# A change to a kernel

A Trainium2 kernel in raw Bass. Each change is traced through the code before it is run; then its result is given, and at the end why.

## The inputs

From the reference program:

~~~python
D_MODEL = 1024
BATCH = 1
SEQ = 256
DEPTH = 2
N_HEADS = 16
HEAD_DIM = D_MODEL // N_HEADS
ROPE_THETA = 10000.0
NORM_EPS = 1e-6
PLE_DIM = 256
N_MIXERS = 2
N_MOBA_LAYERS = (DEPTH + 1) // 2
N_NSA_LAYERS = DEPTH // 2
NEG_INF = -1e30
FORCE_SCORE = 1e30
MOBA_BLOCK = 256
MOBA_TOPK = 3
MOBA_Q_CHUNK = 16
MOBA_IN = 4 * D_MODEL
NSA_KV_GROUPS = 4
NSA_HEADS_PER_GROUP = N_HEADS // NSA_KV_GROUPS
NSA_KV_DIM = NSA_KV_GROUPS * HEAD_DIM
NSA_N_BRANCH = 3
CMP_LEN = 32
CMP_STRIDE = 16
CMP_HIDDEN = 4 * HEAD_DIM
SEL_BLOCK = 64
SEL_TOPN = 16
WINDOW = 512
NSA_Q_CHUNK = 64
NSA_IN = D_MODEL + 2 * NSA_N_BRANCH * NSA_KV_DIM + NSA_N_BRANCH * N_HEADS + D_MODEL
DEPTH_2 = 1
CHUNK = 64
MIX_WIDTH = D_MODEL
LRU_WIDTH = MIX_WIDTH // 2
LRU_BLOCKS = 8
LRU_BLOCK = LRU_WIDTH // LRU_BLOCKS
CONV_WIDTH = 4
LRU_C = 8.0
ATT_WIDTH = MIX_WIDTH - LRU_WIDTH
ATT_HEADS = 8
ATT_HEAD_DIM = ATT_WIDTH // ATT_HEADS
LEFT_CHUNKS = 8
BAND_CHUNKS = LEFT_CHUNKS + 1
REL_CLIP = 128
MEM_LEN = 256
def setup_inputs(seed=0):
    out = dict(first_inputs(seed))
    for name, value in second_inputs(seed + 1).items():
        if name != "x":
            out[name + "_2"] = value
    return out
def setup_inputs(seed=0):
    import zlib
    import numpy as np
    out = dict(_drawn_inputs(seed))
    spreads = {}
    factors = {'norm_gain': 6.655,
     'moba_q_gain': 8.0,
     'moba_k_gain': 8.0,
     'nsa_q_gain': 8.0,
     'nsa_k_gain': 8.0,
     'ple_gate_gain': 64.0,
     'gate_a_b_2': 64.0,
     'gate_x_b_2': 64.0,
     'norm_grp_a_2': 30.632,
     'norm_grp_b_2': 32.336,
     'norm_cross_2': 8.0,
     'norm_mem_2': 8.0,
     'norm_ffn_2': 28.376,
     'norm_final_2': 7.966,
     'norm_mix_2': 8.0,
     'conv_b_2': 8.0,
     'expert_u_2': 2.77}
    for name, (base, spread) in spreads.items():
        noise = np.random.default_rng([zlib.crc32(name.encode()), seed]).standard_normal(out[name].shape)
        drawn = base * np.exp(spread * noise) if base else spread * noise
        out[name] = __import__('jax').numpy.asarray(drawn.astype(out[name].dtype))
    for name, factor in factors.items():
        out[name] = (out[name] * factor).astype(out[name].dtype)
    return out
~~~

## The kernel

This version passes the check below. Parts that the changes do not touch are left out, as marked.

~~~python
import numpy as np
import concourse.bass as bass
from concourse import mybir
from contextlib import ExitStack
FP32 = mybir.dt.float32
F32R = mybir.dt.float32r
U32 = mybir.dt.uint32
ALU = mybir.AluOpType
ACT = mybir.ActivationFunctionType
AX = mybir.AxisListType
P = 128
T = 256
TT = T // P
D = 1024
KT = D // P
# ... lines 16 to 21 left out
UNIT = KT * UC
RING = 4
NCMP, CMP_LEN, CMP_STRIDE = 15, 32, 16
N_KEYS = 128
# ... lines 26 to 37 stand in the diff
          + ["ple1"] * 2 + ["mix_in"] * 5 + ["mix_out"] * 2 + ["mem_k"] * 2 + ["mem_v"] * 2 + ["mem_q"] * 2
          + ["mem_o"] * 2 + ["query"] * 4)
NCHUNK = len(STREAM)
CMP_AT = STREAM.index("cmp") - 2
# ... lines 42 to 44 left out
POOL_UNITS = [2 * RUN.index(s) + 1 for s in ("moba_out", "nsa_out", "mix_out", "mem_o")]
# ... lines 46 to 61 left out
    at, out = 0, {}
# ... lines 63 to 73 left out
def build(nc, x_d, mem_d, keep_d, tab_d, sml_d, frt_d, final_d, w_d, sk_d, ex_d, out_d):
    ctx = ExitStack()
    with ctx:
        def sb(name, shape, dt=FP32):
            return ctx.enter_context(nc.sbuf_tensor(name, shape, dt))
        def sem(name):
            return ctx.enter_context(nc.semaphore(name))
        ghi = sb("ghi", [P, 2, T], F32R)
        glo = sb("glo", [P, 2, T], F32R)
        arena = sb("arena", [P, N_KEYS * T])
        raw = sb("raw", [P, 2, UNIT])
        whi = sb("whi", [P, 2, UNIT], F32R)
        wlo = sb("wlo", [P, 2, UNIT], F32R)
        hT2 = sb("hT2", [P, 2, KT, T], F32R)
        hThi, hTlo = hT2[:, 0], hT2[:, 1]
        keep = sb("keep", [P, NKEEP])
        xw = sb("xw", [P, TT * D])
        sc8 = sb("sc8", [P, 200])
        gact = sb("gact", [P, 2, T])
# ... lines 93 to 100 stand in the diff
        R = arena[:, base:base + 8192]
        rows = R.rearrange("p (t n) -> p t n", t=TT)
        QT = arena[:, base + 8192:base + 10240].rearrange("p (b t) -> p b t", t=T)
        KTb = arena[:, base + 10240:base + 12288].rearrange("p (b t) -> p b t", t=T)
        OR = arena[:, base + 12288:base + 14336].rearrange("p (t n) -> p t n", t=TT)
        S = arena[:, base + 14336:base + 16384]
        at_tab = base + 16384
        tab = arena[:, at_tab:at_tab + NTAB]
# ... lines 109 to 147 left out
        bank = [ctx.enter_context(nc.psum_tensor(f"bank{i}", [P, 512], FP32)) for i in range(8)]
# ... lines 149 to 159 left out
        uhi_ready, ulo_ready, vhi_ready, vlo_ready, ghi_ready, glo_ready = (
            sem(n) for n in ("uhi_ready", "ulo_ready", "vhi_ready", "vlo_ready", "ghi_ready", "glo_ready"))
        iota_ready = sem("iota_ready")
        hotA, hotB, hotC, x_kept = sem("hotA"), sem("hotB"), sem("hotC"), sem("x_kept")
        ex_loaded = [sem(f"ex_loaded{i}") for i in range(XRING)]
        proj_done, takenA, takenV = sem("proj_done"), sem("takenA"), sem("takenV")
        rows_ready, tr_done, tr_taken = sem("rows_ready"), sem("tr_done"), sem("tr_taken")
# ... lines 167 to 183 left out
        sc_done, top_ready, g_exp = sem("sc_done"), sem("top_ready"), sem("g_exp")
        half_done, half_out = sem("half_done"), sem("half_out")
        head_half = sem("head_half")
# ... lines 187 to 193 stand in the diff
        mean_eps, last_root = sem("mean_eps"), sem("last_root")
        final_halved = sem("final_halved")
        vchain, achain = sem("vchain"), sem("achain")
# ... lines 197 to 203 left out
        def group(jobs, out, gates=None):
            return dict(jobs=jobs, out=out, gates=gates)
# ... lines 206 to 244 left out
        def groups_mem():
            for h0 in range(0, MEM_HEADS, 2):
                for t in range(TT):
                    jobs = [dict(q=[QT[:, 2 * h + k, P * t:P * t + P] for k in range(2)],
                                 k=[KTb[:, 2 * h + k, :] for k in range(2)], nk=T, mask=tb("zeros"),
                                 scale=MEM_HD ** -0.5,
# ... lines 251 to 310 left out
        low2, high2 = ([bank[i + j][:, :].rearrange("p (b t) -> p b t", b=2) for j in range(2)] for i in (4, 6))
        la = R[:, 5152:6176].rearrange("p (b t) -> p b t", b=4)
        lb = R[:, 6176:7200].rearrange("p (b t) -> p b t", b=4)
# ... lines 314 to 321 stand in the diff
        cand = KTb.rearrange("p b t -> p (b t)")[:, 0:PH * 64].rearrange("p (h n) -> p h n", h=PH)
        I16ps, iota16ps, KPS = bank[4][:, 0:256], bank[4][:, 256:272], bank[4][:, 272:400]
# ... lines 324 to 402 left out
        def tr_base(name):
            i = NAMES.index(name)
            return sum(len(g) for _, g, _ in TR[:i]), sum(r for _, _, r in TR[:i])
        def tr_all(name):
            return tr_base(name)[0] + len(TR[NAMES.index(name)][1])
# ... lines 408 to 417 stand in the diff
            return (i - 2) // XRING + 1
        vslots = [w for i in range(4) for w in [(i % 2, D if i >= 2 else 0)]]
# ... lines 420 to 426 stand in the diff
            sp_.dma_start(keep[:, :], keep_d).then_inc(keep_loaded, 16)
            for t in range(TT):
                sp_.dma_start(x[:, t], x_d[:, t]).then_inc(x_loaded[t], 16)
            sp_.dma_start(sml[:, 0:n_gains], sml_d[:, 0:n_gains]).then_inc(gains_loaded, 16)
            def load(u):
                if u >= RING:
                    if u - RING in SPLIT_UNITS:
                        sp_.wait_ge(lo_ready, split_before(u - RING) + 1)
                    else:
                        sp_.wait_ge(proj_done, u - RING + 1)
# ... lines 437 to 441 left out
                else:
                    sp_.dma_start(slots[u % RING], w_d[2 * c + u % 2]).then_inc(w_loaded[u % RING], 16)
            for u in range(RING):
                load(u)
            sp_.dma_start(sml[:, n_gains:NSML], sml_d[:, n_gains:NSML]).then_inc(sml_loaded, 16)
            sp_.dma_start(tab, tab_d).then_inc(turn_loaded, 16)
            for u in range(RING, 2 * NCHUNK):
                if u == RING + 4:
                    sp_.dma_start(frt, frt_d).then_inc(frt_loaded, 16)
                if u == 2 * first_of("mem_k"):
                    sp_.wait_ge(y_ready, 1)
                    sp_.dma_start(MEM, mem_d).then_inc(mem_loaded, 16)
                if u == 2 * first_of("query"):
# ... lines 455 to 476 stand in the diff
                sp_.wait_ge(vlo_ready, i - XRING - 1)
                sp_.dma_start(xslots[ex_slot(i)], ex_d[i]).then_inc(ex_loaded[ex_slot(i)], 16)
            with sp_.Fori(1, (NL - 2) // XBODY) as g:
                for j in range(XBODY):
# ... lines 481 to 489 stand in the diff
            for t in range(TT):
                for h in range(2):
                    sp_.wait_ge(out_ready, 2 * t + h + 1)
# ... lines 493 to 506 stand in the diff
            with engine.Fori(1, (NL - 2) // XBODY) as g:
                for i in range(2, 2 + XBODY):
                    iteration(i, lambda s_, n, by=XBODY: engine.wait_ge(s_, g * by + n), g)
        @block.tensor
        def _(pe):
            mm = nc.tensor.matmul
            def transposes(name, some=slice(None)):
                groups, signals = tr_base(name)
                for i, g in list(enumerate(TR[NAMES.index(name)][1]))[some]:
                    n = groups + i
                    pe.wait_ge(rows_ready, signals + g["rows"])
                    if n >= 2:
                        pe.wait_ge(tr_taken, n - 1)
# ... lines 520 to 527 left out
                        last = nc.tensor.transpose(p["bank"][:, T * b + P * t:T * b + P * t + P],
                                                   p["src"][:, t, P * k:P * k + P], ident)
                if TT - 1 in tokens:
                    last.then_inc(piece_done, 1)
            def products(out, hi_pairs, lo_pairs, lo_wait):
                for k, (lhs, rhs) in enumerate(hi_pairs):
                    mm(out, lhs, rhs, start=(k == 0), stop=False)
                lo_wait()
                for k, (lhs, rhs) in enumerate(lo_pairs):
                    last = mm(out, lhs, rhs, start=False, stop=(k == len(lo_pairs) - 1))
                return last
            def rounded_weights(u):
                if u in POOL_UNITS:
                    pe.wait_ge(hi_pool, POOL_UNITS.index(u) + 1)
# ... lines 542 to 640 left out
            def project(c, between=None, pieces=None, inner=None):
# ... lines 642 to 649 left out
                for half in range(2):
# ... lines 651 to 669 left out
                    for i, j in order:
# ... lines 671 to 673 left out
                        for k in range(KT):
                            first, final = i == 0 and k == 0, i == 2 and k == KT - 1
# ... lines 676 to 903 left out
            def by_parts(i, between):
                c = first_of("mix_out") + i
                for half in range(2):
# ... lines 907 to 914 left out
                    def part(j, side, some=slice(None)):
# ... lines 916 to 925 left out
                    if (i, half) == (0, 0):
# ... lines 927 to 932 left out
                        part(1, 1).then_inc(proj_done, 1)
# ... lines 934 to 973 left out
            for q in range(5):
                if q < 4:
                    project(first_of("query") + q, pieces=("ffn", lambda: scaled_piece(3)) if q == 0 else None)
                if q > 0:
                    pe.wait_ge(takenA, taken_before(first_of("query") + q, "A"))
                    for t in range(TT):
                        n = 2 * (q - 1) + t
                        if n >= 2:
                            pe.wait_ge(wt_taken, n - 1)
                        for b in range(4 * q - 4, 4 * q):
                            last = mm(bank[6 + n % 2][:, P * (b % 4):P * (b % 4) + P], QP[:, b, P * t:P * t + P],
                                      subk[:, b, :], start=True, stop=True)
                        last.then_inc(sc_done, 1)
            for t in range(TT):
                for h in range(2):
# ... lines 989 to 1029 stand in the diff
                return ([(out, h[:, k, :], hT2[:, :, k, :]) for k in range(KT)],
                        [(out[:, 1], l[:, k, :], hThi[:, k, :]) for k in range(KT)])
            def out_part(j, t, final, columns=range(2)):
                b, half = v_at(j)
                for h in columns:
                    at = slice(half.start + CW * h, half.start + CW * h + CW)
                    tok = slice(P * t, P * t + P)
                    for i, (g, w) in enumerate(((ghi, whi), (ghi, wlo), (glo, whi))):
# ... lines 1038 to 1043 left out
                last.then_inc(v_done, 1)
            def iteration(i, ge, g):
                if g is None and i < 2:
# ... lines 1047 to 1052 stand in the diff
                    return
                ge(uhi_ready, i - 1)
                ge(a_gelu, i - 1)
                hi_products, lo_products = act_tile(i)
                for k, (out, lhs, rhs) in enumerate(hi_products):
                    mm(out, lhs, rhs, start=(k == 0), stop=False)
                ge(ulo_ready, i - 1)
                for k, (out, lhs, rhs) in enumerate(lo_products):
                    last = mm(out, lhs, rhs, start=False, stop=(k == KT - 1))
                last.then_inc(a_done, 1)
                if g is not None or i > 3:
# ... lines 1064 to 1070 stand in the diff
                pe.wait_ge(glo_ready, i + 1)
                out_tile(i)
            for i in (N_KEYS - 2, N_KEYS - 1):
                pe.wait_ge(vlo_ready, i - 1)
                pe.wait_ge(glo_ready, i + 1)
                if i < N_KEYS - 1:
                    out_part(i, 0, False, (0,))
            out_part(N_KEYS - 1, 0, True, (0,)).then_inc(half_done, 1)
# ... lines 1079 to 1083 left out
        def _(pool):
            G = nc.gpsimd
            QUARTERS = [slice(CW * i, CW * i + CW) for i in range(4)]
            for s, u in enumerate(SPLIT_UNITS):
                if u in POOL_UNITS:
                    pool.wait_ge(w_loaded[u % RING], 16 * (u // RING + 1))
                    pool.wait_ge(proj_done, SPLIT_UNITS[s - 2] + 1)
                    for at in QUARTERS:
                        last = G.tensor_copy(whi[:, u % 2, at], slots[u % RING][:, at])
                    last.then_inc(hi_pool, 1)
                    pool.wait_ge(hi_pool, POOL_UNITS.index(u) + 1)
                else:
                    pool.wait_ge(hi_ready, s + 1 - sum(1 for p in POOL_UNITS if p < u))
# ... lines 1097 to 1124 stand in the diff
            count = [0, 0, 0]
            def step(ins):
                count[0] += 1
                ins.then_inc(achain, 1)
                act.wait_ge(achain, count[0])
            def roots(n):
                count[1] += 1
                act.wait_ge(var_ready, count[1])
# ... lines 1133 to 1142 left out
            def split():
# ... lines 1144 to 1150 left out
                if count[2] > 2:
                    act.wait_ge(proj_done, SPLIT_UNITS[count[2] - 3] + 1)
                A(whi[:, u % 2, :], slots[u % RING], ACT.Copy).then_inc(hi_ready, 1)
# ... lines 1154 to 1156 left out
            def take(c, func=ACT.Copy, scale=1.0, split_first=True):
                if c not in ACROSS and split_first:
                    split_on(c)
                for j, dst in enumerate(destinations(c)):
# ... lines 1161 to 1164 left out
                    if c in ROPED:
# ... lines 1166 to 1168 left out
                        A(sq[n % 2][:, j, 0:ROPE_COLS[n]], src[:, 0:ROPE_COLS[n]], ACT.Square,
                          scale=scale[:, j:j + 1]).then_inc(sq_ready, 1)
# ... lines 1171 to 1174 left out
                    A(dst, src, func, scale=scale if isinstance(scale, float) else scale[:, j:j + 1]).then_inc(takenA, 1)
            def piece_hi_act(name, u):
# ... lines 1177 to 1180 left out
                if p["gain"] is None:
                    A(hThi[:, p["at"]], p["out"], ACT.Copy).then_inc(piece_hi[u], 1)
# ... lines 1183 to 1220 left out
            def attention(phase):
                jobs, n0 = PHASES[phase], FIRST_JOB[phase]
                for i in range(len(jobs) + 3):
# ... lines 1224 to 1238 left out
                    if i < len(jobs):
# ... lines 1240 to 1243 left out
                        A(Psb[n % 3][:, 0:j["nk"]], Msb[n % 3][:, 0:j["nk"]], ACT.Exp, bias=mx[:, n % 4:n % 4 + 1],
                          scale=-1.0, accum_out=sum_of(j)).then_inc(p_ready, 1)
# ... lines 1246 to 1331 left out
            def gate(g):
# ... lines 1333 to 1363 left out
            A(gsq, OR[:, 1, CW:D], ACT.Square, accum_out=ss[:, 1:2]).then_inc(ss_ready, 1)
# ... lines 1365 to 1391 left out
            def part_of_squares(part, at):
                act.wait_ge(takenV, taken_before(first_of("mem_o"), "V") + (2, 3, 4)[part])
# ... lines 1394 to 1407 left out
            for q in range(5):
                if q < 4:
                    take(first_of("query") + q)
                if q > 0:
                    for t in range(TT):
                        n = 2 * (q - 1) + t
                        act.wait_ge(sc_done, n + 1)
# ... lines 1415 to 1465 stand in the diff
                A(gact[:, i % 2, :], bank[4 + i % 2][:, 0:T], ACT.Gelu_apprx_tanh).then_inc(a_gelu, 1)
            def hi_v(i):
                b, at = v_at(i)
                A(whi[:, b, at], xslots[ex_slot(i)][:, D:2 * D], ACT.Copy).then_inc(vhi_ready, 1)
            def hi_g(i):
                A(ghi[:, i % 2, :], gact[:, i % 2, :], ACT.Copy).then_inc(ghi_ready, 1)
            def loaded(i, ge):
                ge(ex_loaded[ex_slot(i)], 16 * ex_uses(i), by=16 * XBODY // XRING)
            def finish_tile(i, ge, g):
                if g is not None or i >= 2:
                    ge(a_done, i + 1)
                    ge(glo_ready, i - 1)
                    A(gact[:, i % 2, :], bank[4 + i % 2][:, T:2 * T], ACT.Copy).then_inc(b_taken, 1)
# ... lines 1479 to 1483 left out
                if g is None and i < 2:
                    A(ghi[:, i, P:T], gact[:, i, P:T], ACT.Copy).then_inc(ghi_ready, 1)
# ... lines 1486 to 1496 left out
            def tail_hi(i):
                if i < N_KEYS:
                    act.wait_ge(ex_loaded[ex_slot(i)], 16 * ex_uses(i))
                    hi_v(i)
            act.wait_ge(a_done, 2)
            expert_loop(act, iteration)
# ... lines 1503 to 1512 stand in the diff
                for h in range(2):
                    at = ss[:, 2 * t + h:2 * t + h + 1]
                    act.wait_ge(half_done, 2 * t + h + 1)
                    step(A(ysq, bank[2 * t + h][:, :], ACT.Square, scale=D ** -0.5, accum_out=at))
# ... lines 1517 to 1520 left out
        def _(dve):
            V = nc.vector
            count = [0, 0]
            def step(ins):
                count[0] += 1
                ins.then_inc(vchain, 1)
                dve.wait_ge(vchain, count[0])
            def rsqrt(n, inv, of=ss):
# ... lines 1529 to 1532 left out
                dve.wait_ge(root_ready, count[1])
# ... lines 1534 to 1556 left out
            def take_transposed(name):
                n0 = tr_base(name)[0]
                for i, g in enumerate(TR[NAMES.index(name)][1]):
# ... lines 1560 to 1563 left out
                    if "odd" in g:
# ... lines 1565 to 1567 left out
                        V.tensor_scalar(g["odd"], src, half_of[:, 1:2], None, ALU.mult).then_inc(tr_taken, 1)
                    elif g["gain"] is None:
                        V.tensor_copy(g["out"], src).then_inc(tr_taken, 1)
# ... lines 1571 to 1625 left out
                    V.tensor_copy(hThi[:, p["at"]], p["out"]).then_inc(piece_hi[u], 1)
                else:
                    V.tensor_tensor(hThi[:, p["at"]], p["out"], p["gain"].unsqueeze(2).to_broadcast([P, 2, T]),
                                    ALU.mult).then_inc(piece_hi[u], 1)
# ... lines 1630 to 1635 left out
                    V.tensor_tensor(hTlo[:, p["at"]], p["out"], hThi[:, p["at"]], ALU.subtract).then_inc(piece_lo[u], 1)
# ... lines 1637 to 1699 left out
            def attention(phase, name=None):
# ... lines 1701 to 1712 left out
                for i in range(len(jobs) + 5):
                    first, second, third = ended(i - 3), ended(i - 4), ended(i - 5)
                    if first:
                        j, gates, factor, total, o, weighted = first
# ... lines 1717 to 1723 left out
                    if second and second[1] is not None:
                        j, gates, factor, total, o, weighted = second
# ... lines 1726 to 1738 left out
                    if first and first[1] is not None:
                        j, gates, factor, total, o, weighted = first
                        issue(V.reciprocal(factor, factor))
                    if second:
                        j, gates, factor, total, o, weighted = second
                        dve.wait_ge(o_done, n0 + i - 3)
                        V.tensor_tensor(j["group"]["out"] if gates is None else weighted, o,
                                        factor.unsqueeze(2).to_broadcast(list(o.shape)), ALU.mult).then_inc(o_taken, 1)
                    if third and third[1] is not None:
                        j, gates, factor, total, o, weighted = third
                        dve.wait_ge(o_taken, j["number"] + 1)
                        issue(V.tensor_reduce(j["group"]["out"], weighted.rearrange("p j d -> p d j"), AX.X, ALU.add))
# ... lines 1751 to 1865 left out
                V.tensor_tensor(hT[:, p["at"]], p["out"], p["gain"].unsqueeze(2).to_broadcast([P, 2, T]),
                                ALU.mult).then_inc(hT_kept, 1)
# ... lines 1868 to 2050 left out
            for n in range(8):
                q, t = n // 2, n % 2
                dve.wait_ge(wt_taken, n + 1)
                top16(*([buf[:, t, b, :] for b in range(4 * q, 4 * q + 4)] for buf in (SCR, V16, I16u)))
            V.tensor_copy(iota16ps, tb("iota16", KEEP, keep))
            for t in range(TT):
# ... lines 2057 to 2059 left out
                second = KPS.rearrange("p (h n) -> p h n", h=PH)
                if t == 1:
                    dve.wait_ge(rows_ready, tr_base("sel0")[1] + 1)
# ... lines 2063 to 2072 left out
                V.tensor_tensor(E, TS, first8.to_broadcast([P, PH, 16]), ALU.subtract).then_inc(top_ready, 1)
# ... lines 2074 to 2088 left out
                if t == 1:
                    dve.wait_ge(tr_done, tr_all("sel0"))
# ... lines 2091 to 2099 left out
                V.tensor_tensor(SEL[:, 2, :].rearrange("p (h n) -> p h n", h=PH), E,
                                first8.to_broadcast([P, PH, 16]), ALU.mult).then_inc(rows_ready, 1)
                if t == 1:
                    dve.wait_ge(x_kept, 1)
                    take_transposed("sel0")
            take_transposed("sel1")
            V.tensor_copy(iota_ps, tb("iota", KEEP, keep)).then_inc(iota_ready, 1)
# ... lines 2107 to 2123 stand in the diff
                V.tensor_tensor(wlo[:, b, at], xslots[ex_slot(i)][:, D:2 * D], whi[:, b, at],
                                ALU.subtract).then_inc(vlo_ready, 1)
            def finish_tile(i, ge, weights, g=None):
                if g is not None or i >= 2:
                    ge(b_taken, i - 1)
                    first = bank[4 + i % 2][:, 0:T]
                    V.tensor_tensor(first, first, gact[:, i % 2, :], ALU.add).then_inc(sum_ready, 1)
# ... lines 2131 to 2133 left out
                V.tensor_tensor(gact[:, i % 2, :], gact[:, i % 2, :], weights, ALU.mult).then_inc(g_ready, 1)
                ge(ghi_ready, i + 1)
                V.tensor_tensor(glo[:, i % 2, :], gact[:, i % 2, :], ghi[:, i % 2, :], ALU.subtract).then_inc(glo_ready, 1)
            rounds = arena[:, T:T + (NL - 2) * T].rearrange("p (g i t) -> p i g t", i=XBODY, t=T)
            def iteration(i, ge, g):
                if g is None and i < 2:
                    if i == 0:
                        for n in range(2):
                            V.tensor_tensor(gact[:, n, P:T], gact[:, n, P:T], Wg[:, T * n + P:T * n + T],
                                            ALU.mult).then_inc(g_ready, 1)
                    ge(ghi_ready, i + 1)
                    V.tensor_tensor(glo[:, i, P:T], gact[:, i, P:T], ghi[:, i, P:T], ALU.subtract).then_inc(glo_ready, 1)
                    return
                if g is not None or i >= 2:
                    ge(uhi_ready, i - 1)
                    V.tensor_tensor(wlo[:, i % 2, 0:D], xslots[ex_slot(i)][:, 0:D], whi[:, i % 2, 0:D],
                                    ALU.subtract).then_inc(ulo_ready, 1)
# ... lines 2151 to 2153 left out
            dve.wait_ge(a_gelu, 2)
            dve.wait_ge(wt_taken, T // 8 + 8)
            for n in range(2):
                last = V.tensor_tensor(gact[:, n, 0:P], gact[:, n, 0:P], Wg[:, T * n:T * n + P], ALU.mult)
            step(last)
            for n in range(2):
                last = V.tensor_copy(ghi[:, n, 0:P], gact[:, n, 0:P])
            step(last)
            for n in range(2):
                V.tensor_tensor(glo[:, n, 0:P], gact[:, n, 0:P], ghi[:, n, 0:P], ALU.subtract).then_inc(head_half, 1)
# ... lines 2164 to 2179 stand in the diff
            for t in range(TT):
                one, full, y, z = var[:, t:t + 1], var[:, 4 + t:5 + t], tmp[:, t:t + 1], tmp[:, 4 + t:5 + t]
                inv = rinv[:, t:t + 1]
# ... lines 2183 to 2199 left out
        to, at = (kept, KEEP[name]) if name in KEEP else (tab, TAB[name])
# ... lines 2201 to 2296 left out
~~~

## The check

Each version is built for the chip and then run in the instruction-level simulator with its race detector on. The run must end, and the outputs must be finite and agree with the reference within bounds. A version can fail by a data race, a semaphore race, a deadlock, NaN or inf, wrong values, a read of memory that it has not written, or a refusal by the build. The simulator fills memory that was never written with NaN and refuses most reads of bytes that still belong to an earlier tile. The race detector takes semaphore waits and drains, with what follows from them, as order. Queue order serves between TensorE's matmuls and transposes, except in the row-tile case below; on another engine it does not order a compute instruction's write after an earlier compute instruction's read, whatever the distance. It also counts as data races, when nothing orders them, two engines on one PSUM bank and 32-partition quadrant, reads included; two matmuls from different row tiles of one tiling mode into one bank and quadrant; and two Pool instructions in which different Q7 cores both read or both write the same 16 partitions, the cores being counted from each operand's start partition. A wait on an engine's compute instruction covers its earlier compute instructions. Most reads of SBUF or PSUM bytes last written under another tensor's name are refused, padding included.

## Change 1, to the kernel above

~~~diff
--- before.py
+++ after.py
@@ -26,12 +26,24 @@
 PH = 8
 XRING = 3
 XBODY = 6
-NL = 2 + XBODY * 16
+NL = 2 + XBODY * 13
 NA = N_KEYS - NL
 E_AT = (12, 23)
 ACT_GATES = 2
 SEL0_AT = 19
-SEL1_AT = 28
+SEL1_AT = 27
+G0 = 29
+GROUPS_W = T // 8
+G1 = G0 + GROUPS_W // 2
+HEAD = [(NA + 2 * tile + part, tile, part) for tile in range(2) for part in range(2)]
+RAW_OF = [i % 4 if i < G0 - 5 else i % 3 for i in range(NA)] + [0, 1, 2, 0]
+SPLIT_OF = [i % 4 if i < G0 - 5 else i % 3 for i in range(NA)] + [0, 1, 2, 3]
+LAST_OF_FOUR = G0 - 6
+def before(ring, i):
+    earlier = [j for j in range(i) if ring[j] == ring[i]]
+    return earlier[-1] if earlier else None
+def pair_of(i):
+    return range(2 * (i - G0), 2 * (i - G0) + 2) if G0 <= i < G1 else range(0)
 SCALE = HD ** -0.5
 MEM_HEADS, MEM_HD = 4, 256
 STREAM = (["moba_in"] * 8 + ["moba_out"] * 2 + ["ple0"] * 2 + ["nsa_in"] * 7 + ["cmp"] * 2 + ["nsa_out"] * 2
@@ -93,8 +105,11 @@
         x = xw[:, :].rearrange("p (t n) -> p t n", t=TT)
         idxT = xw[:, 0:3 * T].rearrange("p (s t) -> p s t", s=3)
         gates = idxT[:, 2, :].rearrange("p (g j) -> p g j", j=8)
-        first_hot = [raw[:, i // 2, D * (i % 2):D * (i % 2) + D].rearrange("p (j n) -> p j n", j=8) for i in (2, 3, 0, 1)]
-        second_hot = [w[:, i, 0:D].rearrange("p (j n) -> p j n", j=8) for i in (1, 0) for w in (whi, wlo)]
+        aslots, ahi, alo = ([w[:, i // 2, D * (i % 2):D * (i % 2) + D] for i in range(4)] for w in (raw, whi, wlo))
+        first_hot = [w.rearrange("p (j n) -> p j n", j=8) for w in (aslots[3], xw[:, D:2 * D])]
+        second_hot = [w.rearrange("p (j n) -> p j n", j=8) for w in (ahi[3], alo[3])]
+        staged = [gact[:, 0], gact[:, 1], xw[:, 3 * T:4 * T]]
+        spill = nc.dram_tensor("spill", (NA, P, T), FP32, kind="Internal").ap()
         slots = [raw[:, 0, :], raw[:, 1, :], arena[:, 0:UNIT], arena[:, UNIT:2 * UNIT]]
         xslots = [raw[:, 1, :], raw[:, 0, :], xw[:, :]]
         base = 2 * UNIT
@@ -187,7 +202,8 @@
         hot_ready, wt_done, wt_taken = sem("hot_ready"), sem("wt_done"), sem("wt_taken")
         aex_loaded = [sem(f"aex_loaded{i}") for i in range(4)]
         auhi_ready, aulo_ready, aa_done, aa_gelu = (sem(n) for n in ("auhi_ready", "aulo_ready", "aa_done", "aa_gelu"))
-        wm_taken = sem("wm_taken")
+        act_stored = sem("act_stored")
+        act_back = [sem(f"act_back{i}") for i in range(4)]
         b_taken, sum_ready = sem("b_taken"), sem("sum_ready")
         a_done, a_gelu, g_ready, v_done = sem("a_done"), sem("a_gelu"), sem("g_ready"), sem("v_done")
         out_ready, out_stored = sem("out_ready"), sem("out_stored")
@@ -314,8 +330,7 @@
         MEM = R[:, 2080:4128].rearrange("p (t n) -> p t n", t=TT)
         gsq = R[:, 4128:4640]
         iota_ps = bank[4][:, 0:P]
-        wbank = bank[5:8]
-        kept_w = [xw[:, 3 * T + 8 * NA * i:3 * T + 8 * NA * i + 8 * NA].rearrange("p (n t) -> p n t", t=8) for i in range(3)]
+        wbank = bank[6:8]
         QP = R[:, 0:4096].rearrange("p (b t) -> p b t", b=16)
         SCR = R[:, 4096:8192].rearrange("p (t b n) -> p t b n", t=TT, b=16)
         subk = QT.rearrange("p b t -> p (b t)").rearrange("p (b n) -> p b n", b=16)
@@ -408,10 +423,9 @@
         final = arena[:, 0:D]
         yout = arena[:, D:D + TT * D].rearrange("p (t n) -> p t n", t=TT)
         ysq = arena[:, 3 * D:3 * D + CW]
-        aslots, ahi, alo = ([w[:, i // 2, D * (i % 2):D * (i % 2) + D] for i in range(4)] for w in (raw, whi, wlo))
-        head = [(NA + k, tile, part) for k, (tile, part) in
-                enumerate(sorted(((q // 2, q % 2) for q in range(4)), key=lambda tp: (2 * tp[0] + tp[1] - NA) % 4))]
-        head_first = [q for q in head if q[2] == 0]
+        head_first = [q for q in HEAD if q[2] == 0]
+        def early_bank(i):
+            return bank[6 + i % 2] if i < G0 else bank[5] if i <= G1 else bank[5 + (i - G1) % 3]
         def ex_slot(i):
             return (i - 2) % XRING
         def ex_uses(i):
@@ -420,7 +434,7 @@
         def v_at(i):
             b, at = (i % 2, D) if i < NL else vslots[(i - NL) % 4]
             return b, slice(at, at + D)
-        ahead_act = [arena[:, T * (NL + i):T * (NL + i) + T] for i in range(NA)]
+        act_again = [arena[:, 14 * T + T * (m % 32):14 * T + T * (m % 32) + T] for m in range(NA)]
         @block.sync
         def _(sp_):
             n_gains = 8 * len(NORMS)
@@ -455,22 +469,30 @@
                     sp_.wait_ge(o_done, FIRST_JOB[3] + len(PHASES[3]))
                     sp_.dma_start(subk.rearrange("p b n -> p (b n)"), sk_d).then_inc(sk_loaded, 16)
                 load(u)
-            for i in range(NA):
+            def store_act(i):
+                sp_.wait_ge(aa_gelu, i + 1)
+                sp_.dma_start(spill[i], staged[i % 3]).then_inc(act_stored, 16)
+            for i in range(NA + 4):
                 if i < 2:
                     sp_.wait_ge(lo_ready, len(SPLIT_UNITS) - 3)
                 elif i < 4:
                     sp_.wait_ge(lo_ready, len(SPLIT_UNITS) - 2)
                 else:
-                    sp_.wait_ge(aulo_ready, i - 3)
-                sp_.dma_start(aslots[i % 4], ex_d[NL + i][:, 0:D]).then_inc(aex_loaded[i % 4], 16)
-            for i, tile, part in head:
-                sp_.wait_ge(aulo_ready, i - 3)
-                sp_.dma_start(aslots[i % 4], ex_d[tile][:, D * part:D * part + D]).then_inc(aex_loaded[i % 4], 16)
+                    sp_.wait_ge(aulo_ready, before(RAW_OF, i) + 1)
+                if i < NA:
+                    rows_of_u = ex_d[NL + i][:, 0:D]
+                else:
+                    _, tile, part = HEAD[i - NA]
+                    rows_of_u = ex_d[tile][:, D * part:D * part + D]
+                sp_.dma_start(aslots[RAW_OF[i]], rows_of_u).then_inc(aex_loaded[RAW_OF[i]], 16)
+                if i >= 6:
+                    store_act(i - 6)
+            for i in range(NA - 2, NA):
+                store_act(i)
             for i in range(2, 2 + XRING):
-                if i < 4:
-                    sp_.wait_ge(wt_done, T // 4 - (4, 0)[i - 2])
-                else:
-                    sp_.wait_ge(wm_taken, T // 8)
+                sp_.wait_ge(aulo_ready, NA + 3 if i == 2 else NA + 4)
+                sp_.wait_ge(wt_done, T // 4)
+                sp_.wait_ge(act_stored, 16 * NA)
                 sp_.dma_start(xslots[ex_slot(i)], ex_d[i]).then_inc(ex_loaded[ex_slot(i)], 16)
             ex_rounds = ex_d[2:NL].rearrange("(g j) p n -> j g p n", j=XBODY)
             for i in range(2 + XRING, 2 + XBODY):
@@ -481,9 +503,14 @@
                     sp_.wait_ge(vlo_ready, g * XBODY + (2 + j - XRING - 1))
                     sp_.dma_start(xslots[ex_slot(2 + j)], ex_rounds[j, bass.ds(g, 1)].rearrange("o p n -> (o p) n"))\
                        .then_inc(ex_loaded[ex_slot(2 + j)], 16)
+            sp_.wait_ge(g_ready, 14 + 32)
             for i in range(NL, N_KEYS):
                 sp_.wait_ge(vlo_ready, i - XRING - 1)
                 sp_.dma_start(xslots[ex_slot(i)][:, D:2 * D], ex_d[i][:, D:2 * D]).then_inc(ex_loaded[ex_slot(i)], 16)
+                m = i - NL
+                if m >= 4:
+                    sp_.wait_ge(g_ready, i - 3)
+                sp_.dma_start(act_again[m], spill[m]).then_inc(act_back[m % 4], 16)
             sp_.wait_ge(a_done, NL)
             sp_.wait_ge(g_ready, NL)
             sp_.dma_start(final, final_d).then_inc(final_loaded, 16)
@@ -493,14 +520,6 @@
                     at = slice(CW * h, CW * h + CW)
                     sp_.dma_start(out_d[:, t, at], yout[:, t, at]).then_inc(out_stored, 16)
             sp_.wait_ge(out_stored, 64)
-        def w_groups(engine, group):
-            for n in range(8):
-                group(n, lambda s_, k, by=1: engine.wait_ge(s_, by * n + k) if by * n + k > 0 else None,
-                      lambda by, k: slice(by * n + k, by * n + k + 1))
-            with engine.Fori(0, (T // 8 - 8) // 12) as g:
-                for i in range(8, 20):
-                    group(i, lambda s_, k, by=1: engine.wait_ge(s_, g * (12 * by) + (by * i + k)),
-                          lambda by, k: bass.ds(g * (12 * by) + (by * i + k), 1))
         def expert_loop(engine, iteration):
             for i in range(2 + XBODY):
                 iteration(i, lambda s_, n, by=XBODY: engine.wait_ge(s_, n) if n > 0 else None, None)
@@ -989,41 +1008,51 @@
                     last = mm(bank[2 * t + h][:, :], ident, x[:, t, CW * h:CW * h + CW], start=True, stop=False,
                               skip_group_check=True)
             last.then_inc(x_kept, 1)
+            def early_product(i, done):
+                h, l = (w[SPLIT_OF[i]].rearrange("p (k n) -> p k n", k=KT) for w in (ahi, alo))
+                products(early_bank(i)[:, 0:T], [(h[:, k, :], t[:, k, :]) for k in range(KT) for t in (hThi, hTlo)],
+                         [(l[:, k, :], hThi[:, k, :]) for k in range(KT)],
+                         lambda: pe.wait_ge(aulo_ready, i + 1)).then_inc(done, 1)
+            def w_group(n):
+                first, second = first_hot[n % 2], second_hot[n % 2].bitcast(FP32)
+                pe.wait_ge(hotB, n + 1)
+                pe.wait_ge(hotA, n + 1)
+                pe.wait_ge(hotC, n + 1)
+                for h in range(2):
+                    if n == 0:
+                        pe.wait_ge(aa_gelu, G0 - h)
+                    else:
+                        pe.wait_ge(wt_taken, 8 + 2 * (n - 1) + h + 1)
+                    for j in range(4):
+                        last = mm(wbank[h][:, P * j:P * j + P], first[:, 4 * h + j, :], second[:, 4 * h + j, :],
+                                  start=True, stop=True)
+                    last.then_inc(wt_done, 1)
             for i in range(NA):
                 pe.wait_ge(auhi_ready, i + 1)
                 if i < 2:
                     pe.wait_ge(wt_taken, 7 + i)
+                elif i < G0:
+                    pe.wait_ge(aa_gelu, i - 1)
+                elif i == G0:
+                    pe.wait_ge(tr_taken, tr_all("sel0"))
+                elif i <= G1:
+                    pe.wait_ge(aa_gelu, i)
                 else:
-                    pe.wait_ge(aa_gelu, i - 1)
-                h, l = (w[i % 4].rearrange("p (k n) -> p k n", k=KT) for w in (ahi, alo))
-                products(bank[6 + i % 2][:, 0:T], [(h[:, k, :], t[:, k, :]) for k in range(KT) for t in (hThi, hTlo)],
-                         [(l[:, k, :], hThi[:, k, :]) for k in range(KT)],
-                         lambda: pe.wait_ge(aulo_ready, i + 1)).then_inc(aa_done, 1)
+                    pe.wait_ge(wt_taken, 8 + T // 4 + i - G1 - 2)
+                early_product(i, aa_done)
                 if i == SEL0_AT:
                     transposes("sel0")
                 if i == SEL1_AT:
                     transposes("sel1")
+                for n in pair_of(i):
+                    w_group(n)
             for n, (i, tile, part) in enumerate(head_first):
                 pe.wait_ge(auhi_ready, i + 1)
-                pe.wait_ge(aa_gelu, NA - 1 + n)
-                h, l = (w[i % 4].rearrange("p (k n) -> p k n", k=KT) for w in (ahi, alo))
-                products(bank[6 + n % 2][:, 0:T], [(h[:, k, :], t[:, k, :]) for k in range(KT) for t in (hThi, hTlo)],
+                pe.wait_ge(aa_gelu, NA - 2 + n)
+                h, l = (w[SPLIT_OF[i]].rearrange("p (k n) -> p k n", k=KT) for w in (ahi, alo))
+                products(bank[5 + n][:, 0:T], [(h[:, k, :], t[:, k, :]) for k in range(KT) for t in (hThi, hTlo)],
                          [(l[:, k, :], hThi[:, k, :]) for k in range(KT)],
                          lambda: pe.wait_ge(aulo_ready, i + 1)).then_inc(a_done, 1)
-            pe.wait_ge(a_gelu, 2)
-            pe.wait_ge(tr_taken, tr_all("sel1"))
-            def w_group(n, ge, at):
-                first, second = first_hot[n % 4], second_hot[n % 4].bitcast(FP32)
-                ge(hotB, 1)
-                ge(hotA, 1)
-                ge(hotC, 1)
-                for h in range(2):
-                    ge(wt_taken, 8 - 2 + h, 2)
-                    for j in range(4):
-                        last = mm(wbank[(2 * n + h) % 3][:, P * j:P * j + P], first[:, 4 * h + j, :], second[:, 4 * h + j, :],
-                                  start=True, stop=True)
-                    last.then_inc(wt_done, 1)
-            w_groups(pe, w_group)
             def act_tile(j):
                 h, l = (w[:, j % 2, 0:D].rearrange("p (k n) -> p k n", k=KT) for w in (whi, wlo))
                 out = bank[4 + j % 2][:, :].rearrange("p (s t) -> p s t", s=2)
@@ -1047,6 +1076,7 @@
                     if i == 0:
                         for n in range(2):
                             pe.wait_ge(head_half, n + 1)
+                            pe.wait_ge(aulo_ready, NA + 2 + 2 * n)
                             out_part(n, 0, False)
                     ge(glo_ready, i + 1)
                     out_part(i, 1, False).then_inc(v_done, 1)
@@ -1064,7 +1094,6 @@
                     ge(vlo_ready, i - 3)
                     ge(glo_ready, i - 1)
                     out_tile(i - 2)
-            pe.wait_ge(aulo_ready, NA + 4)
             expert_loop(pe, iteration)
             for i in range(NL - 2, N_KEYS - 2):
                 pe.wait_ge(vlo_ready, i - 1)
@@ -1097,28 +1126,16 @@
                 for at in QUARTERS if u in POOL_UNITS else [slice(0, UNIT)]:
                     last = G.tensor_tensor(wlo[:, u % 2, at], slots[u % RING][:, at], whi[:, u % 2, at], ALU.subtract)
                 last.then_inc(lo_ready, 1)
-            WA8 = arena[:, T * NL:T * N_KEYS].rearrange("p (n g t) -> p g n t", g=T // 8, t=8)
-            def weigh_ahead(n, at):
-                G.tensor_tensor(at, kept_w[n % 3], at, ALU.mult).then_inc(wm_taken, 1)
-            for i in range(NA):
+            def w_gates(n):
+                hot = first_hot[n % 2][:, 0:8 - ACT_GATES]
+                pool.wait_ge(hot_ready, n + 1)
+                gate = gates[:, n, 0:8 - ACT_GATES]
+                G.tensor_tensor(hot, hot, gate.unsqueeze(2).to_broadcast([P, 8 - ACT_GATES, P]), ALU.mult).then_inc(hotA, 1)
+            for i in range(NA + 4):
                 pool.wait_ge(auhi_ready, i + 1)
-                G.tensor_tensor(alo[i % 4], aslots[i % 4], ahi[i % 4], ALU.subtract).then_inc(aulo_ready, 1)
-            for i, tile, part in head:
-                pool.wait_ge(auhi_ready, i + 1)
-                G.tensor_tensor(alo[i % 4], aslots[i % 4], ahi[i % 4], ALU.subtract).then_inc(aulo_ready, 1)
-            pool.wait_ge(tr_taken, tr_all("sel1"))
-            def w_group(n, ge, at):
-                hot = first_hot[n % 4][:, 0:8 - ACT_GATES]
-                ge(hot_ready, 1)
-                gate = gates[:, at(1, 0), 0:8 - ACT_GATES].rearrange("p g j -> p (g j)")
-                G.tensor_tensor(hot, hot, gate.unsqueeze(2).to_broadcast([P, 8 - ACT_GATES, P]), ALU.mult).then_inc(hotA, 1)
-                if n > 1:
-                    ge(wt_taken, 8 - 2, 2)
-                    weigh_ahead(n - 2, WA8[:, at(1, -2)].rearrange("p g n t -> p (g n) t"))
-            w_groups(pool, w_group)
-            for n in range(T // 8 - 2, T // 8):
-                pool.wait_ge(wt_taken, 8 + 2 * n + 2)
-                weigh_ahead(n, WA8[:, n])
+                G.tensor_tensor(alo[SPLIT_OF[i]], aslots[RAW_OF[i]], ahi[SPLIT_OF[i]], ALU.subtract).then_inc(aulo_ready, 1)
+                for n in pair_of(i - 1):
+                    w_gates(n)
         @block.scalar
         def _(act):
             A = nc.scalar.activation
@@ -1415,51 +1432,50 @@
                         A(SCR[:, t, 4 * q - 4:4 * q, :], bank[6 + n % 2][:, :].rearrange("p (b n) -> p b n", b=4),
                           ACT.Copy).then_inc(wt_taken, 1)
             def ahead_hi(i):
-                act.wait_ge(aex_loaded[i % 4], 16 * (i // 4 + 1))
+                act.wait_ge(aex_loaded[RAW_OF[i]], 16 * RAW_OF[:i + 1].count(RAW_OF[i]))
                 if i < 4:
                     act.wait_ge(proj_done, 2 * NCHUNK - 1 + i // 2)
                 else:
-                    act.wait_ge(aa_done, i - 3)
-                A(ahi[i % 4], aslots[i % 4], ACT.Copy).then_inc(auhi_ready, 1)
+                    act.wait_ge(aa_done, before(SPLIT_OF, i) + 1)
+                A(ahi[SPLIT_OF[i]], aslots[RAW_OF[i]], ACT.Copy).then_inc(auhi_ready, 1)
+            W4 = arena[:, :].rearrange("p (n g t) -> p g t n", g=T // 4, t=4)
+            def w_out(n):
+                for h in range(2):
+                    act.wait_ge(wt_done, 2 * n + h + 1)
+                    A(W4[:, 2 * n + h], wbank[h][:, :].rearrange("p (t n) -> p t n", t=4), ACT.Copy).then_inc(wt_taken, 1)
+            def w_gates(n):
+                hot = first_hot[n % 2]
+                act.wait_ge(hot_ready, n + 1)
+                for j in range(8 - ACT_GATES, 8):
+                    last = A(hot[:, j, :], hot[:, j, :], ACT.Copy, scale=gates[:, n, j:j + 1])
+                last.then_inc(hotC, 1)
             for i in range(4):
                 ahead_hi(i)
             for i in range(NA):
                 act.wait_ge(aa_done, i + 1)
-                A(ahead_act[i], bank[6 + i % 2][:, 0:T], ACT.Gelu_apprx_tanh).then_inc(aa_gelu, 1)
-                ahead_hi(i + 4)
+                if i >= 3:
+                    act.wait_ge(act_stored, 16 * (i - 2))
+                A(staged[i % 3], early_bank(i)[:, 0:T], ACT.Gelu_apprx_tanh).then_inc(aa_gelu, 1)
+                for n in pair_of(i):
+                    w_out(n)
+                for j in range(i + 1, NA + 3):
+                    if before(SPLIT_OF, j) == i:
+                        ahead_hi(j)
+                for n in pair_of(i + 1):
+                    w_gates(n)
                 if i in E_AT:
                     act.wait_ge(top_ready, E_AT.index(i) + 1)
                     A(E, E, ACT.Exp).then_inc(g_exp, 1)
-            W4 = arena[:, 0:T * NL].rearrange("p (n g t) -> p g t n", g=T // 4, t=4)
-            def w_out(n, ge, at, back):
-                for h in range(2):
-                    w = wbank[(2 * (n - back) + h) % 3][:, :].rearrange("p (t n) -> p t n", t=4)
-                    ge(wt_done, h + 1 - 2 * back, 2)
-                    A(W4[:, at(2, h - 2 * back)].rearrange("p g t n -> p (g t) n"), w[:, :, 0:NL], ACT.Copy)
-                    if h == 0:
-                        ge(wm_taken, -2 - back)
-                    A(kept_w[(n - back) % 3][:, :, 4 * h:4 * h + 4], w[:, :, NL:N_KEYS].rearrange("p t n -> p n t"),
-                      ACT.Copy).then_inc(wt_taken, 1)
             def head_gelu(n):
                 tile = head_first[n][1]
                 act.wait_ge(a_done, n + 1)
-                A(gact[:, tile, :], bank[6 + n % 2][:, 0:T], ACT.Gelu_apprx_tanh).then_inc(a_gelu, 1)
-            head_gelu(0)
-            def w_group(n, ge, at):
-                if n == 1:
-                    head_gelu(1)
-                hot = first_hot[n % 4]
-                ge(hot_ready, 1)
-                for j in range(8 - ACT_GATES, 8):
-                    last = A(hot[:, j, :], hot[:, j, :], ACT.Copy,
-                             scale=gates[:, at(1, 0), j:j + 1].rearrange("p g j -> p (g j)"))
-                last.then_inc(hotC, 1)
-                if n > 1:
-                    w_out(n, ge, at, 2)
-            act.wait_ge(tr_taken, tr_all("sel1"))
-            w_groups(act, w_group)
-            for n in range(T // 8 - 2, T // 8):
-                w_out(n, lambda s_, k, by=1: act.wait_ge(s_, by * n + k), lambda by, k: slice(by * n + k, by * n + k + 1), 0)
+                act.wait_ge(act_stored, 16 * (NA - 2 + n))
+                A(gact[:, tile, :], bank[5 + n][:, 0:T], ACT.Gelu_apprx_tanh).then_inc(a_gelu, 1)
+            act.wait_ge(wt_done, T // 4)
+            act.wait_ge(aex_loaded[RAW_OF[NA + 3]], 16 * RAW_OF.count(RAW_OF[NA + 3]))
+            A(ahi[SPLIT_OF[NA + 3]], aslots[RAW_OF[NA + 3]], ACT.Copy).then_inc(auhi_ready, 1)
+            for n in range(2):
+                head_gelu(n)
             def hi_u(i):
                 A(whi[:, i % 2, 0:D], xslots[ex_slot(i)][:, 0:D], ACT.Copy).then_inc(uhi_ready, 1)
             def gelu(i):
@@ -1503,10 +1519,10 @@
             finish_tile(NL - 1, lambda s_, n: act.wait_ge(s_, n), None)
             tail_hi(NL)
             tail_hi(NL + 1)
-            act.wait_ge(wm_taken, T // 8)
             for i in range(NL, N_KEYS):
                 act.wait_ge(v_done, i - 1)
-                A(ghi[:, i % 2, :], ahead_act[i - NL], ACT.Copy).then_inc(ghi_ready, 1)
+                act.wait_ge(g_ready, i + 1)
+                A(ghi[:, i % 2, :], arena[:, T * i:T * i + T], ACT.Copy).then_inc(ghi_ready, 1)
                 tail_hi(i + 2)
             A(root[:, 2:4], rinv[:, 0:2], ACT.Sqrt)
             for t in range(TT):
@@ -2107,17 +2123,18 @@
             iota8 = iota_ps.unsqueeze(1).to_broadcast([P, 8, P])
             idx8 = idxT.rearrange("p s (g j) -> p s g j", j=8)
             dve.wait_ge(iota_ready, 1)
-            def w_group(n, ge, at):
-                ge(wt_done, -6, 2)
+            def w_group(n):
+                if n == 0:
+                    dve.wait_ge(aulo_ready, LAST_OF_FOUR + 1)
+                if n >= 2:
+                    dve.wait_ge(wt_done, 2 * n - 2)
                 for s, hot, ready in ((0, first_hot, hot_ready), (1, second_hot, hotB)):
-                    if n < 4 and s == 0:
-                        dve.wait_ge(aulo_ready, NA + n + 1)
-                    elif n < 4:
-                        dve.wait_ge(a_done, n // 2 + 1)
-                    index = idx8[:, s, at(1, 0)].rearrange("p g j -> p (g j)")
-                    V.tensor_tensor(hot[n % 4], iota8, index.unsqueeze(2).to_broadcast([P, 8, P]),
+                    if n < 2 and s == 1:
+                        dve.wait_ge(aa_done, LAST_OF_FOUR + 1)
+                    V.tensor_tensor(hot[n % 2], iota8, idx8[:, s, n].unsqueeze(2).to_broadcast([P, 8, P]),
                                     ALU.is_equal).then_inc(ready, 1)
-            w_groups(dve, w_group)
+            for n in range(GROUPS_W):
+                w_group(n)
             Wg = arena[:, :]
             def lo_v(i):
                 b, at = v_at(i)
@@ -2164,16 +2181,23 @@
             dve.wait_ge(wt_taken, T // 4 + 8)
             expert_loop(dve, iteration)
             finish_tile(NL - 1, lambda s_, n: dve.wait_ge(s_, n), Wg[:, T * (NL - 1):T * NL])
-            dve.wait_ge(wm_taken, T // 8)
+            def weigh_again(i):
+                if i < N_KEYS:
+                    m = i - NL
+                    w = Wg[:, T * i:T * i + T]
+                    dve.wait_ge(act_back[m % 4], 16 * (m // 4 + 1))
+                    V.tensor_tensor(w, act_again[m], w, ALU.mult).then_inc(g_ready, 1)
             def tail_lo(i):
                 if i < N_KEYS:
                     dve.wait_ge(vhi_ready, i - 1)
                     lo_v(i)
+            weigh_again(NL)
             tail_lo(NL)
             tail_lo(NL + 1)
             for i in range(NL, N_KEYS):
                 dve.wait_ge(ghi_ready, i + 1)
-                V.tensor_tensor(glo[:, i % 2, :], ahead_act[i - NL], ghi[:, i % 2, :], ALU.subtract).then_inc(glo_ready, 1)
+                V.tensor_tensor(glo[:, i % 2, :], Wg[:, T * i:T * i + T], ghi[:, i % 2, :], ALU.subtract).then_inc(glo_ready, 1)
+                weigh_again(i + 1)
                 tail_lo(i + 2)
             dve.wait_ge(final_loaded, 16)
             V.tensor_scalar(final, final, -0.5, None, ALU.mult).then_inc(final_halved, 1)
~~~

### Trace

1. Hunks in order.
- Constants: NL becomes 2+6*13 = 80, NA = 48, G0 = 29, GROUPS_W = 32, G1 = 45. HEAD uses indices 48..51; RAW_OF and SPLIT_OF are new slot tables; LAST_OF_FOUR = 23.
- Buffers: two-deep `first_hot` (raw slot 3, xw[D:2D]) and `second_hot` (ahi[3], alo[3]); `staged` (gact[0], gact[1], xw[768:1024]); DRAM `spill`.
- Semaphores: `wm_taken` goes; `act_stored` (one) and `act_back` (four) arrive.
- PSUM: `wbank` is banks 6 and 7; `early_bank` picks 5, 6 or 7. `act_again` is arena tiles 14..45.
- Sync: ring loads interleaved with `store_act`, the gate before expert loads, and the tail reload.
- TensorE, Pool, ScalarE, VectorE: the W groups move inside the early loop; the tail multiplies by weights late.

2. Ring tables. For i<24 the slot is i%4, so slot 3 ends at i=23. From 24 on it is i%3: before(24)=20, before(25)=21, before(26)=22, before(27)=24, before(48)=45, before(50)=47. ScalarE issues `ahead_hi(j)` when `before(SPLIT_OF, j) == i`: 24 after 20, 27 after 24, 50 after 47. Index 51 is split 3, previous user 23, and `range(i + 1, NA + 3)` stops at 50, so 51 is issued once, later, after `wt_done` reaches 64. `auhi_ready` therefore counts in index order. The raw load of 51 reuses slot 0 after `aulo_ready` 49, which is index 48. This closes.

3. Hot buffers. Does VectorE overwrite live data? `dve.wait_ge(aulo_ready, LAST_OF_FOUR + 1)` covers Pool's read of raw slot 3 (i=23), and ScalarE's read through `auhi_ready`; `aa_done` 24 covers ahi[3] and alo[3]. xw[D:2D] held x, freed by `x_kept`, already waited on by VectorE. For n>=2, `wt_done` 2n-2 means both halves of group n-2. No conflict there.

4. PSUM. Group 0 half 0 writes bank 6 after `aa_gelu` 29 (gelu 28, bank 6); half 1 writes bank 7 after 28 (gelu 27, bank 7). Later halves wait for `wt_taken` 8+2(n-1)+h+1, the preceding read of that bank. Products 29..45 use bank 5, each after the preceding gelu. Product 46 uses bank 6 after `wt_taken` 71, product 47 bank 7 after 72. Head products: bank 5 after gelu 45, bank 6 after gelu 46. `iota_ps` stays in bank 4, which nothing else writes until tile 2. The transposes' banks are left out.

5. Could the W groups deadlock? ScalarE at i=28 runs `w_gates` 0 and 1, needing `hot_ready` 2, which VectorE reaches after sel1 (TensorE i=27). Pool at i=30 runs its gates 0 and 1, needing auhi 31, issued by ScalarE at i=27. TensorE at i=29 then runs groups 0 and 1, and ScalarE at i=29 drains them. Middle, i=36: groups 14 and 15, gated by ScalarE at 35 and Pool at 37; Pool at 37 needs auhi 38, issued at 34. Last, i=44: groups 30 and 31, Pool at 45 needing auhi 46, issued at 42. It runs on.

6. Arena writes. `w_out(0)` writes all 128 tiles in steps, over SCR, tables and SEL. It follows `wt_done`, which follows hotB, which follows all of VectorE's selection work; the sel1 transposes are earlier on TensorE. Old `ahead_act` is no longer in the arena, so nothing live is lost. The last VectorE head half waits `wt_taken` 40, groups 0..15, tokens 0..127, as it needs.

7. Stores through `staged`. ScalarE: `if i >= 3: act.wait_ge(act_stored, 16 * (i - 2))`, then it writes `staged[i % 3]`. Sync: `sp_.wait_ge(aa_gelu, i + 1)` then `sp_.dma_start(spill[i], staged[i % 3]).then_inc(act_stored, 16)`. At i=3 ScalarE waits for 16, meaning that store 0 has read gact[0]. Which stores can be out at that time? Gelu 1 and gelu 2 wait for no store. Store 0 is issued at sync step 6, store 1 at step 7, store 2 at step 8. Step 7 first waits for aulo of 3, step 8 for aulo of 4; aulo of 4 follows gelu 0 only. So all three can be in flight together with nothing between them but the queue.

8. Does the queue order them? The Trainium skill's page "DMA: Bandwidth & Descriptors" says completion is not FIFO per issuing engine, that each participating engine adds to the semaphore as its own share lands, and that two DMAs in flight on one semaphore can satisfy a wait meant for the first. So the 16 can be made up of increments of stores 0, 1 and 2 while part of store 0 is still reading gact[0].

9. Middle trip, i=20: the wait is 288, for stores 0..17. Gelu 19 required 272, nominally stores 0..16. Stores 18 and 19 need gelu 18 and 19 and sync's `aulo_ready` waits, none of which needs store 17, so both may be out beside 17. Loads between them carry other semaphores, and none waits for a store. Last trip: `head_gelu(0)` waits 736 while stores 46 and 47 may be in flight. The only exact waits are totals, `16 * NA` = 768 on sync and on no earlier one.

10. Is there a separate edge that saves step 7? ScalarE gets no other store signal before the staged write, and sync never waits for `act_stored` between stores. None is printed. The reload uses four semaphores, `act_back[m % 4]`, so there the increments are kept apart. The same fact also leaves gelu 3's write unordered against store 0's read.

11. Tail. Sync waits `g_ready` 46, so tiles 0..45 have used their weights before tiles 14..45 are refilled. For m>=4, `g_ready` i-3 means weigh_again(i-4) is done, before `act_back[m % 4]` is raised again and well before slot m%32 recurs. At i=84 sync needs vlo 80 (tile 81, done before VectorE's loop) and `g_ready` 81. The spill read follows `act_stored` 768. `glo` reads Wg after `ghi_ready`, which follows `g_ready` i+1. `final` and `yout` lie in tiles 0..11, ysq in 12..13. Values and progress hold.

12. Expert loads start after aulo 51 or 52, all `wt_done` and all stores, so raw and xw are free. Operands are legal: Pool sees only SBUF, and one PSUM input per VectorE instruction.

13. Weighing up: slots, banks, progress and tail close. The certain fault on the printed lines is the shared `act_stored`, met first at gelu 3, where a threshold of 16 can be met by increments of different stores. The forecast is a semaphore race; a report as a data race on `staged` is the second possibility.

Verdict before the run: it fails with a semaphore race (chance of passing: 21 in 100).

### Result

The version failed with a semaphore race.

~~~text
SemaphoreRace: Activation (I-10412) waits for semaphore $217 act_stored >= 16, which can be met by SP (I-250) (incremented it to 16) and also by SP (I-258) (incremented it to 48): on hardware the wait may pass after either.
~~~

## Trying a fix

Steps 7 to 9 already found this. Activation waits for `act_stored` >= 16 at gelu 3; SP I-250 is likely store 0, and I-258, which reached 48, likely store 2. All three stores share one count, so each `staged` slot needs its own semaphore, at every wait.

~~~diff
--- before.py
+++ after.py
@@ -203,5 +203,5 @@
         aex_loaded = [sem(f"aex_loaded{i}") for i in range(4)]
         auhi_ready, aulo_ready, aa_done, aa_gelu = (sem(n) for n in ("auhi_ready", "aulo_ready", "aa_done", "aa_gelu"))
-        act_stored = sem("act_stored")
+        act_stored = [sem(f"act_stored{i}") for i in range(3)]
         act_back = [sem(f"act_back{i}") for i in range(4)]
         b_taken, sum_ready = sem("b_taken"), sem("sum_ready")
@@ -472,5 +472,5 @@
             def store_act(i):
                 sp_.wait_ge(aa_gelu, i + 1)
-                sp_.dma_start(spill[i], staged[i % 3]).then_inc(act_stored, 16)
+                sp_.dma_start(spill[i], staged[i % 3]).then_inc(act_stored[i % 3], 16)
             for i in range(NA + 4):
                 if i < 2:
@@ -493,5 +493,6 @@
                 sp_.wait_ge(aulo_ready, NA + 3 if i == 2 else NA + 4)
                 sp_.wait_ge(wt_done, T // 4)
-                sp_.wait_ge(act_stored, 16 * NA)
+                for s in range(3):
+                    sp_.wait_ge(act_stored[s], 16 * len(range(s, NA, 3)))
                 sp_.dma_start(xslots[ex_slot(i)], ex_d[i]).then_inc(ex_loaded[ex_slot(i)], 16)
             ex_rounds = ex_d[2:NL].rearrange("(g j) p n -> j g p n", j=XBODY)
@@ -1455,5 +1456,5 @@
                 act.wait_ge(aa_done, i + 1)
                 if i >= 3:
-                    act.wait_ge(act_stored, 16 * (i - 2))
+                    act.wait_ge(act_stored[i % 3], 16 * (i // 3))
                 A(staged[i % 3], early_bank(i)[:, 0:T], ACT.Gelu_apprx_tanh).then_inc(aa_gelu, 1)
                 for n in pair_of(i):
@@ -1470,5 +1471,5 @@
                 tile = head_first[n][1]
                 act.wait_ge(a_done, n + 1)
-                act.wait_ge(act_stored, 16 * (NA - 2 + n))
+                act.wait_ge(act_stored[tile], 16 * len(range(tile, NA, 3)))
                 A(gact[:, tile, :], bank[5 + n][:, 0:T], ACT.Gelu_apprx_tanh).then_inc(a_gelu, 1)
             act.wait_ge(wt_done, T // 4)
~~~

Store i waits for gelu i, which waits for store i-3 on the same semaphore, so each semaphore has one store in flight and every threshold is exact. The head gelus wait for all 16 stores of their slot, a count of 256. Two more semaphores should fit, since `act_stored` was number 217. The main risk is a second fault behind the first, in left-out uses of `gact` or the transposes' banks. Chance of passing: 77 in 100.

The patched version passed the check.

The pass confirms that the shared `act_stored` was the fault, and no second fault shows in the simulator; the patched version was not run on a chip. The patch cures it: each semaphore has one store in flight, stores of different slots may still overlap, and the change stays whole. It costs two more semaphores. `aex_loaded` was already split by slot and `act_back` by `m % 4`, and they need no mending. The naming of the two stores, given as likely, fits their counts.

## Why change 1 failed

The deciding rule is in the Trainium skill's page "DMA: Bandwidth & Descriptors": completion is not FIFO per issuing engine, so two DMAs in flight on one semaphore can meet a wait meant for the first.

By that page a chip is exposed too: gelu 3 could overwrite gact[0] while store 0 still reads it, so `spill` would hold wrong activations (not run). The original kernel kept `ahead_act` in the arena and stored no activations to DRAM.

The trace in hindsight. Steps 7 and 8 decided it. The counts in step 9 are right: 288, 272, 736 and 768. Step 10 is right that no other wait orders the stores.

Step 4 is false in "Products 29..45 use bank 5, each after the preceding gelu": product 29 waits for `tr_taken` at `tr_all("sel0")`; only 30..45 wait for a gelu.

Step 6 is false in "The last VectorE head half waits `wt_taken` 40": that wait stands before columns `0:P`, the first of VectorE's two `wt_taken` waits on W groups; 72 comes later.

Step 4 left the transposes' banks open because their lines are left out; the patched version's run found no conflict in the simulator. The data race named second, on `staged`, has the same cause and is absent from the patched version.

To carry over. When a change adds DMAs, loads or stores, that share one semaphore, list which of them can be in flight together at each wait; if more than one increments the semaphore, a count that covers only some of them does not show which have finished.
